# Opening phase of the trunk kernel: staging of the first weight pieces, queues and order of the opening loads, and the order of the first k tile's matmuls

A Trainium2 kernel in raw Bass, reviewed for correctness before it was run.

## The reference

~~~python
import math
import jax, jax.numpy as jnp
from jax import lax
import numpy as np
D_MODEL = 1024
BATCH = 1
SEQ = 512
DEPTH = 2
CHUNK = 64
Q_BLOCK = 128
N_HEADS = 8
QK_NOPE_DIM = 128
QK_ROPE_DIM = 64
V_HEAD_DIM = 128
Q_LORA_RANK = 512
KV_LORA_RANK = 256
ROPE_THETA = 10000.0
MAX_POS_OFFSET = 16384
CONV_WIDTH = 3
D_FF = ((8 * D_MODEL // 3 + 255) // 256) * 256
RMS_EPS = 1e-6
N_MLA_LAYERS = (DEPTH + 1) // 2
N_CONV_LAYERS = DEPTH // 2
MLA_IN_DIM = Q_LORA_RANK + KV_LORA_RANK + QK_ROPE_DIM
kernel_name = "hybrid_mla_shortconv_swiglu_trunk"
def rms_norm(x, g):
    xf = x.astype(jnp.float32)
    y = xf * lax.rsqrt(jnp.mean(xf * xf, axis=-1, keepdims=True) + RMS_EPS)
    return (y * g.astype(jnp.float32)).astype(x.dtype)
def rope_tables(positions):
    inv_freq = 1.0 / (ROPE_THETA ** (jnp.arange(0, QK_ROPE_DIM, 2, dtype=jnp.float32) / QK_ROPE_DIM))
    ang = positions.astype(jnp.float32)[..., None] * inv_freq
    return jnp.cos(ang), jnp.sin(ang)
def apply_rope(x, cos, sin):
    xf = x.astype(jnp.float32)
    x1, x2 = jnp.split(xf, 2, axis=-1)
    out = jnp.concatenate([x1 * cos - x2 * sin, x1 * sin + x2 * cos], axis=-1)
    return out.astype(x.dtype)
def chunk_causal_mla_attention(q_n, q_r, k_n, k_r, v):
    bsz, seq, h, _ = q_n.shape
    nb = seq // Q_BLOCK
    scale = 1.0 / math.sqrt(QK_NOPE_DIM + QK_ROPE_DIM)
    qn_b = q_n.reshape(bsz, nb, Q_BLOCK, h, QK_NOPE_DIM).transpose(1, 0, 2, 3, 4)
    qr_b = q_r.reshape(bsz, nb, Q_BLOCK, h, QK_ROPE_DIM).transpose(1, 0, 2, 3, 4)
    k_chunk = jnp.arange(seq) // CHUNK
    def one_block(args):
        qn, qr, blk = args
        q_chunk = (blk * Q_BLOCK + jnp.arange(Q_BLOCK)) // CHUNK
        s = (jnp.einsum('bqhd,bkhd->bhqk', qn, k_n).astype(jnp.float32)
             + jnp.einsum('bqhd,bkd->bhqk', qr, k_r).astype(jnp.float32)) * scale
        mask = k_chunk[None, :] <= q_chunk[:, None]
        s = jnp.where(mask[None, None], s, jnp.float32(-1e30))
        p = jax.nn.softmax(s, axis=-1).astype(v.dtype)
        return jnp.einsum('bhqk,bkhd->bqhd', p, v)
    out = lax.map(one_block, (qn_b, qr_b, jnp.arange(nb)))
    return out.transpose(1, 0, 2, 3, 4).reshape(bsz, seq, h, V_HEAD_DIM)
def mla_mixer(h, positions, w_in, g_cq, g_ckv, w_uq, w_ukv, w_o):
    bsz, seq, _ = h.shape
    proj = h @ w_in
    c_q = proj[..., :Q_LORA_RANK]
    c_kv = proj[..., Q_LORA_RANK:Q_LORA_RANK + KV_LORA_RANK]
    k_r = proj[..., Q_LORA_RANK + KV_LORA_RANK:]
    c_q = rms_norm(c_q, g_cq)
    c_kv = rms_norm(c_kv, g_ckv)
    q = (c_q @ w_uq).reshape(bsz, seq, N_HEADS, QK_NOPE_DIM + QK_ROPE_DIM)
    q_n, q_r = q[..., :QK_NOPE_DIM], q[..., QK_NOPE_DIM:]
    kv = (c_kv @ w_ukv).reshape(bsz, seq, N_HEADS, QK_NOPE_DIM + V_HEAD_DIM)
    k_n, v = kv[..., :QK_NOPE_DIM], kv[..., QK_NOPE_DIM:]
    cos, sin = rope_tables(positions)
    q_r = apply_rope(q_r, cos[:, :, None, :], sin[:, :, None, :])
    k_r = apply_rope(k_r, cos, sin)
    attn = chunk_causal_mla_attention(q_n, q_r, k_n, k_r, v)
    return attn.reshape(bsz, seq, N_HEADS * V_HEAD_DIM) @ w_o
def short_conv_mixer(h, w_in, conv_w, w_out):
    bcx = h @ w_in
    b_gate = bcx[..., :D_MODEL]
    c_gate = bcx[..., D_MODEL:2 * D_MODEL]
    xp = bcx[..., 2 * D_MODEL:]
    u = c_gate * xp
    u_conv = lax.conv_general_dilated(
        u, conv_w[:, None, :].astype(u.dtype), window_strides=(1,),
        padding=[(CONV_WIDTH - 1, 0)], dimension_numbers=('NWC', 'WIO', 'NWC'),
        feature_group_count=D_MODEL)
    return (b_gate * u_conv) @ w_out
def swiglu(h, w_gate, w_up, w_down):
    return (jax.nn.silu(h @ w_gate) * (h @ w_up)) @ w_down
def setup_inputs(seed: int = 0) -> dict:
    key = jax.random.key(seed)
    ks = jax.random.split(key, 24)
    def w(k, shape, fan_in):
        return jax.random.normal(k, shape, jnp.float32) * (fan_in ** -0.5)
    def gain(k, shape):
        return 1.0 + 0.05 * jax.random.normal(k, shape, jnp.float32)
    x = jax.random.normal(ks[0], (BATCH, SEQ, D_MODEL), jnp.float32)
    offset = jax.random.randint(ks[1], (BATCH, 1), 0, MAX_POS_OFFSET, dtype=jnp.int32)
    positions = (offset + jnp.arange(SEQ, dtype=jnp.int32)[None, :]).astype(jnp.int32)
    L_a, L_b = N_MLA_LAYERS, N_CONV_LAYERS
    return {
        "x": x,
        "positions": positions,
        "mla_norm": gain(ks[2], (L_a, D_MODEL)),
        "mla_w_in": w(ks[3], (L_a, D_MODEL, MLA_IN_DIM), D_MODEL),
        "mla_g_cq": gain(ks[4], (L_a, Q_LORA_RANK)),
        "mla_g_ckv": gain(ks[5], (L_a, KV_LORA_RANK)),
        "mla_w_uq": w(ks[6], (L_a, Q_LORA_RANK, N_HEADS * (QK_NOPE_DIM + QK_ROPE_DIM)), Q_LORA_RANK),
        "mla_w_ukv": w(ks[7], (L_a, KV_LORA_RANK, N_HEADS * (QK_NOPE_DIM + V_HEAD_DIM)), KV_LORA_RANK),
        "mla_w_o": w(ks[8], (L_a, N_HEADS * V_HEAD_DIM, D_MODEL), N_HEADS * V_HEAD_DIM),
        "conv_norm": gain(ks[9], (L_b, D_MODEL)),
        "conv_w_in": w(ks[10], (L_b, D_MODEL, 3 * D_MODEL), D_MODEL),
        "conv_w": w(ks[11], (L_b, CONV_WIDTH, D_MODEL), CONV_WIDTH),
        "conv_w_out": w(ks[12], (L_b, D_MODEL, D_MODEL), D_MODEL),
        "ffn_norm": gain(ks[13], (DEPTH, D_MODEL)),
        "ffn_w_gate": w(ks[14], (DEPTH, D_MODEL, D_FF), D_MODEL),
        "ffn_w_up": w(ks[15], (DEPTH, D_MODEL, D_FF), D_MODEL),
        "ffn_w_down": w(ks[16], (DEPTH, D_FF, D_MODEL), D_FF),
        "final_norm": gain(ks[17], (D_MODEL,)),
    }
def reference(x, positions, mla_norm, mla_w_in, mla_g_cq, mla_g_ckv, mla_w_uq,
              mla_w_ukv, mla_w_o, conv_norm, conv_w_in, conv_w, conv_w_out,
              ffn_norm, ffn_w_gate, ffn_w_up, ffn_w_down, final_norm):
    h = x
    for i in range(DEPTH):
        j = i // 2
        if i % 2 == 0:
            h = h + mla_mixer(rms_norm(h, mla_norm[j]), positions, mla_w_in[j],
                              mla_g_cq[j], mla_g_ckv[j], mla_w_uq[j], mla_w_ukv[j], mla_w_o[j])
        else:
            h = h + short_conv_mixer(rms_norm(h, conv_norm[j]), conv_w_in[j],
                                     conv_w[j], conv_w_out[j])
        h = h + swiglu(rms_norm(h, ffn_norm[i]), ffn_w_gate[i], ffn_w_up[i], ffn_w_down[i])
    return rms_norm(h, final_norm)
_drawn_inputs = setup_inputs
def setup_inputs(seed=0):
    import zlib
    import numpy as np
    out = dict(_drawn_inputs(seed))
    spreads = {}
    factors = {'mla_norm': 3.256,
     'mla_g_cq': 5.611,
     'mla_g_ckv': 3.639,
     'ffn_norm': 3.196,
     'conv_norm': 4.398}
    for name, (base, spread) in spreads.items():
        noise = np.random.default_rng([zlib.crc32(name.encode()), seed]).standard_normal(out[name].shape)
        drawn = base * np.exp(spread * noise) if base else spread * noise
        out[name] = __import__('jax').numpy.asarray(drawn.astype(out[name].dtype))
    for name, factor in factors.items():
        out[name] = (out[name] * factor).astype(out[name].dtype)
    return out
~~~

## The kernel before

This version passed the check below.

Parts that the change does not touch are left out, as marked.

~~~python
from collections import Counter
from contextlib import ExitStack, contextmanager
import math
import numpy as np
import concourse.bass as bass
from concourse import mybir
F32 = mybir.dt.float32
F32R = mybir.dt.float32r
I32 = mybir.dt.int32
ALU = mybir.AluOpType
ACT = mybir.ActivationFunctionType
AX_X = mybir.AxisListType.X
ds = bass.ds
P = 128
SEQ = 512
TOK = SEQ // P
D = 1024
KD = D // P
HEADS, NOPE, ROPE, VDIM = 8, 128, 64, 128
QRANK, KVRANK = 512, 256
KQ, KKV = QRANK // P, KVRANK // P
D_FF = (8 * D // 3 + 255) // 256 * 256
KF = D_FF // P
CONV = 3
EPS = 1e-6
SCALE = 1.0 / math.sqrt(NOPE + ROPE)
HALF = ROPE // 2
SLOT = KD * 2 * P
PAIRS = HEADS // 2
DOWN_K = [range(0, 8), range(8, 16), range(16, KF)]
UQ_N = KQ * 2 * (NOPE + ROPE)
UKV_N = KKV * 2 * (NOPE + VDIM)
DOWN_N = [len(ks) * 2 * P for ks in DOWN_K]
DOWN_AHEAD = (DOWN_N * 3)[2:8]
LAST_K = [range(0, 8), range(8, 14), range(14, KF)]
LAST_ORDER = [(0, 1, 2)] * 2 + [(0, 2, 1)] * 2
LAST_N = [len(LAST_K[i]) * 2 * P for order in LAST_ORDER for i in order]
VEC_ROWS = [("mla_norm", KD), ("mla_g_cq", KQ), ("mla_g_ckv", KKV), ("ffn_norm0", KD), ("conv_norm", KD),
            ("ffn_norm1", KD), ("final_norm", KD), ("conv_w", CONV * KD)]
VEC = {}
for _name, _rows in VEC_ROWS:
    VEC[_name] = sum(r for _, r in VEC_ROWS[:len(VEC)])
N_VEC = sum(r for _, r in VEC_ROWS)
FREQ, SIGN, HALF_PI, HEAD_MASK = N_VEC, N_VEC + 1, N_VEC + 2, N_VEC + 3
N_COLS = N_VEC + 5
PT_STEP = 3 * P
QN, QR = 0, 2 * SEQ
KN = QR + SEQ
VV = KN + 2 * SEQ
PT = [VV + TOK * 2 * VDIM, VV + TOK * 2 * VDIM + TOK * PT_STEP + P]
MASK_K = PT[0]
MID_TILES = -(-(PT[1] + TOK * PT_STEP) // SEQ)
CKV = (HEADS - KKV) * SEQ
K_PAIRS = KD // 2
HT = SEQ // 2
BLOCK = K_PAIRS * P
X_B11, X_B12, X_B21, X_B22, X_T1, X_T2, X_T3, X_T4, X_FORMS = range(9)
X_PAIR = X_FORMS * HT
TILE_BYTES = SEQ * 4
PHASE = 256
PLACE = 32
SUMS_AT = [0, 6 * TILE_BYTES]
FORMS_AT = 12 * TILE_BYTES + PLACE
INNER_AT = FORMS_AT + 2 * K_PAIRS * X_PAIR * 4
INNER_HI_AT = PLACE
HELD = 5
MIXER_IN_AT = 2 * MID_TILES * TILE_BYTES + PLACE
MID_AT = [i * MID_TILES * TILE_BYTES + PLACE for i in range(2)]
TAIL_HI_AT, TAIL_LO_AT = ([FORMS_AT + n * TILE_BYTES for n in at] for at in ((10, 14, 2, 6), (12, 0, 4, 8)))
MIX_AT = INNER_AT + 2 * KD * TILE_BYTES
CONV_AT = HEAD_OUT_AT = (INNER_AT, INNER_AT + KD * TILE_BYTES)
SIN_AT, SQ_AT, *SECOND_AT, SOFTMAX_AT = (INNER_AT + (2 * KD + i) * TILE_BYTES for i in range(5))
ARENA = INNER_AT + KF * TILE_BYTES
INNER_TAIL_AT = [FORMS_AT + n * TILE_BYTES for n in (10, 18)]
DOWN_SUMS_AT = [FORMS_AT + n * TILE_BYTES for n in (26, 29)]
PI_BELOW = 3.1415925
ROUND = 1.5 * 2.0 ** 23
FIRST_K = ((0, 1), (1, 2), (2, 3), (3, 5), (5, KD))
FIRST_N = 3 * P
FIRST_PIECES = [(int(k0 >= 5), (k0 - 5 * (k0 >= 5)) * FIRST_N, (k1 - 5 * (k0 >= 5)) * FIRST_N) for k0, k1 in FIRST_K]
WARM_UP = 13
MASKED = -float(2.0 ** 93)
Q_BANKS, K_BANKS, V_BANKS, TURNED, HEAD_BANKS = (4, 5, 6), (1, 2), (4, 5), ((7, 0, 1, 3), (7, 0, 6, 0)), (3, 7)
LATENT_BANKS, KEY_BANK, CQ_BANKS = (4, 5), 6, (1, 2, 0, 3)
W_O_BANKS, DOWN_BANKS, CONV_OUT_BANKS = ((4, 5), (2, 6)), ((4, 5), (6, 7)), ((0, 1), (2, 3))
GATE_BANK, UP_BANK = 4, 0
LEFT_BANKS, HALF_BANKS = (4, 5, 7, 6), (7, 5)
ROUND_USES = dict(b0=5, b1=4, b2=3, b3=4, b4=2, b5=2, b6=2, b7=3)
PROB = [[h * 1280 + x for x in (0, 128, 384, 768)] for h in range(2)]
def two_pi_parts():
    rest, parts = 2 * math.pi, []
    for _ in range(2):
        exponent = math.floor(math.log2(rest))
        unit = 2.0 ** (exponent - 11)
        parts.append(math.floor(rest / unit) * unit)
        rest -= parts[-1]
    return parts + [rest]
class Tally:
    def __init__(self):
# ... lines 100 to 108 left out
    def loop(self, engine, rounds, **per):
# ... lines 110 to 115 left out
        self.here, self.per, self.i = Counter(), {}, None
def wait(engine, semaphore, count):
    if not (isinstance(count, int) and count == 0):
        engine.wait_ge(semaphore, count)
def turned_view(t, h, qi):
    c0 = PT[h] + qi * P
    return t[:, c0:c0 + TOK * PT_STEP].rearrange("p (j c) -> p j c", j=TOK)[:, 0:qi + 1, 0:P]
def build(nc, x, head_in, positions, weights_in, out):
    with ExitStack() as ctx:
        def sb(name, cols, dt=F32):
            return ctx.enter_context(nc.sbuf_tensor(name, [P, cols], dt))
        def sem(name):
            return ctx.enter_context(nc.semaphore(name))
# ... lines 129 to 134 left out
        assert (nc.sbuf_base - arena_at) % PHASE == 0
        def placed(name, at, cols, dt=F32R):
            return nc.alloc_sbuf_tensor_at(name, [P, cols], dt, offset=arena_at + at)
        a_hi, a_lo = (placed(n, MIXER_IN_AT + i * KD * TILE_BYTES, KD * SEQ) for i, n in enumerate(("a_hi", "a_lo")))
# ... lines 139 to 153 left out
        DOWN_SUMS = tuple(placed(n, at, 3 * BLOCK) for n, at in zip(("down_s_hi", "down_s_lo"), DOWN_SUMS_AT))
# ... lines 155 to 159 left out
        w_hi, w_lo = ([t[:, PLACE // 4 + i * SLOT:PLACE // 4 + (i + 1) * SLOT] for t in split_slots] for i in range(2))
        work = sb("work", 6 * SEQ)
        cos = sb("cos", SEQ)
        rstd = sb("rstd", SEQ)
        acc = sb("acc", SEQ)
        ident, ones = sb("ident", P), sb("ones", P)
        row_max, exp_bias, row_sum, row_inv = (placed(n, SOFTMAX_AT + 32 * i, 8, F32)
                                               for i, n in enumerate(("row_max", "exp_bias", "row_sum", "row_inv")))
        (token_rms, token_sum, x_scale, x_scale2, latent_sum, latent_rms, latent_scale, query_sum, query_scale) = (
            numbers[:, k * TOK:(k + 1) * TOK] for k in range(9))
        eps, act_scratch = numbers[:, 9 * TOK:9 * TOK + 1], numbers[:, 9 * TOK + 1:9 * TOK + 2]
        bank = [ctx.enter_context(nc.psum_tensor(f"bank{b}", [P, SEQ], F32)) for b in range(8)]
        A, MID, HEAD_OUT = (a_hi, a_lo), (mid_hi, mid_lo), (oo_hi, oo_lo)
        CONV_IN, INNER, X = (u_hi, u_lo), (inner_hi, inner_lo), (x_hi, x_lo)
        TAIL_FORMS = list(zip(tail_hi, tail_lo))
        LATENT = tuple(t[:, CKV:CKV + KKV * SEQ] for t in HEAD_OUT)
        def tile(t, m, n=SEQ):
            return t[:, m * SEQ:m * SEQ + n]
        x_tokens = [work[:, j % 3 * D:(j % 3 + 1) * D] for j in range(TOK)]
        query_squares = [acc[:, :], sq[:, :], work[:, 3 * SEQ:4 * SEQ], work[:, 4 * SEQ:5 * SEQ]]
        def piece(t, i):
            s, c0, c1 = FIRST_PIECES[i]
            return t[s][:, c0:c1]
        def final_x(m):
            return raw[m // TOK][:, m % TOK * SEQ:(m % TOK + 1) * SEQ]
        top, bottom_ = cos[:, :], work[:, 3 * SEQ:4 * SEQ]
        def half_of(t, h):
            return t[:, h * HT:(h + 1) * HT]
        def y_half(j, half):
            return xT[:, j * D + half * SEQ:j * D + (half + 1) * SEQ]
        sums = work[:, 0:3 * BLOCK]
        rstd2 = tile(work, 3)
        mix_b, mix_y, mix_u = ([tile(mix, w + b) for b in range(2)] for w in (0, 2, 4))
        copies = [[t[:, g * HT:(g + 1) * HT] for t in (work[:, 5 * SEQ:6 * SEQ], acc, cos)] for g in range(2)]
        def gate_half(m, half):
            return work[:, (3 + m) * SEQ + half * HT:(3 + m) * SEQ + (half + 1) * HT]
        def gain(name, m):
            return vec[:, ds(m + VEC[name], 1)] if not isinstance(m, int) else vec[:, VEC[name] + m:VEC[name] + m + 1]
        SWAPPED = ((slice(0, ROPE), slice(ROPE, P)), (slice(ROPE, P), slice(0, ROPE)))
        OWN, OTHER = ([[slice(half + g * HALF, half + (g + 1) * HALF) for half in (0, ROPE)] for g in order] for order in ((0, 1), (1, 0)))
        def tap(t, m):
            return vec[:, VEC["conv_w"] + t * KD + m:VEC["conv_w"] + t * KD + m + 1]
# ... lines 202 to 251 left out
        left_ready, right_ready = sem("left_ready"), sem("right_ready")
        out_stored = sem("out_stored")
        formed = [sem(f"formed{s}") for s in range(2)]
        sums_hi = [sem(f"sums_hi{s}") for s in range(2)]
        sums_split = [sem(f"sums_split{s}") for s in range(2)]
        product_done = {n: sem(f"product{n}_done") for n in (1, 2, 3, 5, 6)}
        product_copied = sem("product_copied")
        x_scaled, x_formed, x_hi_made, x_split = sem("x_scaled"), sem("x_formed"), sem("x_hi_made"), sem("x_split")
        inner_formed, inner_tail_high, inner_split = sem("inner_formed"), sem("inner_tail_high"), sem("inner_split")
        part_summed, u_made = sem("part_summed"), sem("u_made")
        gate_scaled, result_added = sem("gate_scaled"), sem("result_added")
        inner_ready = sem("inner_ready")
        step = sem("step")
        own = sem("own")
        block = ctx.enter_context(nc.Block())
        @block.sync
        def _(sp):
            T = Tally()
            def load_x(i):
                cols = slice(N_COLS + FIRST_K[i][0] * SEQ if i else 0, N_COLS + FIRST_K[i][1] * SEQ)
                sp.dma_start(head[:, cols], head_in[:, cols]).then_inc(x_loaded[i], 16)
            def load(s, c, n=SLOT):
                wait(sp, w_split[s], T.add(f"slot{s}") - 1)
                sp.dma_start(raw[s][:, 0:n].rearrange("p (o n) -> p o n", o=1),
                             weights_in[ds(c, 1), :, 0:n].rearrange("o p n -> p o n")).then_inc(raw_loaded[s], 16)
            def loads(c0, rounds, sizes):
                per = len(sizes)
                with T.loop(sp, rounds, slot0=per // 2, slot1=per // 2) as i:
                    for k, n in enumerate(sizes):
                        load(k % 2, i * per + (c0 + k), n)
                return c0 + rounds * per
            def load_piece(i):
                sl, c0, c1 = FIRST_PIECES[i]
                sp.dma_start(piece(raw, i), weights_in[sl, :, c0:c1]).then_inc(piece_loaded[i], 16)
            for i in range(len(FIRST_K)):
                load_piece(i)
                load_x(i)
            T.add("slot0")
            T.add("slot1")
            load(0, 2)
            for j in range(TOK):
                if j == 3:
                    sp.wait_ge(tokens_squared, 1)
                sp.dma_start(x_tokens[j], x[j * P:(j + 1) * P, :]).then_inc(tokens_loaded[j], 16)
            for c, n in [(3, SLOT), (4, UQ_N), (5, UKV_N)]:
                load(c % 2, c, n)
            c = loads(6, PAIRS - 1, [UQ_N, UKV_N])
            c = loads(c, 2, [SLOT] * 2)
            for layer in range(2):
                c = loads(c, KF // 2, [SLOT] * 2)
                if layer == 0:
                    c = loads(c, 2, DOWN_N * 2)
                    c = loads(c, 8, [SLOT] * 2)
            for k, n in enumerate(LAST_N):
                load(k % 2, c + k, n)
            for j in range(TOK - 1):
                sp.wait_ge(left_ready, j + 1)
                sp.wait_ge(right_ready, j + 1)
                sp.dma_start(out[j * P:(j + 1) * P, :], xT[:, j * D:(j + 1) * D]).then_inc(out_stored, 16)
            for half, ready in ((1, right_ready), (0, left_ready)):
                sp.wait_ge(ready, TOK)
                sp.dma_start(out[(TOK - 1) * P:, half * SEQ:(half + 1) * SEQ], y_half(TOK - 1, half)).then_inc(out_stored, 16)
            sp.wait_ge(out_stored, 16 * (TOK + 1))
        @block.gpsimd
        def _(pool):
            pool.wait_ge(piece_hi, 4)
            pool.dma_start(sin[:, :].bitcast(I32), positions.partition_broadcast(P)).then_inc(positions_loaded, 16)
            n = [0]
# ... lines 320 to 340 left out
            for h in range(2):
                pool.wait_ge(key_ready, h + 1)
                rows = OTHER[h][0]
                pool.tensor_copy(tile(a_lo, KQ + KKV + h)[rows, :], mid_lo[rows, MASK_K:MASK_K + SEQ]).then_inc(key_masked, 1)
                pool.wait_ge(key_masked, h + 1)
            pool.wait_ge(rope_ready, 1)
            for m in range(2, KQ):
                add_query_squares(m)
            def split(s, n=SLOT):
                pool.wait_ge(hi_split[s], T.add(f"slot{s}") - 1)
                pool.tensor_tensor(w_lo[s][:, 0:n], raw[s][:, 0:n], w_hi[s][:, 0:n], ALU.subtract).then_inc(w_split[s], 1)
            T = Tally()
            T.add("slot0", 3)
# ... lines 354 to 362 left out
        def _(pe):
            T = Tally()
            def open_bank(b):
                wait(pe, drained[b], T.add(f"b{b}") - 1)
            def taken(b):
                pe.wait_ge(drained[b], T.now(f"b{b}"))
            def product(o, lhs, rhs, start, stop):
                pe.matmul(o, lhs[0], rhs[0], start=start, stop=False, skip_group_check=True)
                pe.matmul(o, lhs[0], rhs[1], start=False, stop=False, skip_group_check=True)
                return pe.matmul(o, lhs[1], rhs[0], start=False, stop=stop, skip_group_check=True)
            def slot(s, c0):
                return w_hi[s][:, c0:c0 + P], w_lo[s][:, c0:c0 + P]
            def operand(buf, k):
# ... lines 376 to 379 left out
            def chunk(s, banks, buf, ks=range(KD), first=True, last=True, ready=None, n0=0):
                pe.wait_ge(w_split[s], T.add(f"slot{s}"))
                if first:
                    for b in banks:
                        open_bank(b)
                k_tiles(s, banks, buf, ks, first, last, ready, n0).then_inc(chunk_done[s], 1)
            def k_tiles(s, banks, buf, ks, first, last, ready=None, n0=0):
                for n, k in enumerate(ks):
                    if ready is not None and buf is X:
                        pe.wait_ge(x_split, ready + k // 2 * 2 + 1)
                    elif ready is not None:
                        pe.wait_ge(operand_ready, ready + k + 1)
                    for m, b in enumerate(banks):
                        mm = product(bank[b][:, :], slot(s, ((n0 + n) * len(banks) + m) * P), operand(buf, k),
# ... lines 394 to 401 left out
                open_bank(b)
                for j in range(TOK):
                    mm = pe.matmul(bank[b][:, j:j + 1], squares[:, j * P:(j + 1) * P], ones[:, 0:1], start=True, stop=True)
                mm.then_inc(stat_summed, 1)
            def spread(b, diagonals):
                open_bank(b)
                for j in range(TOK):
                    pe.wait_ge(token_scales, T.add("scales"))
                    mm = pe.matmul(bank[b][:, j * P:(j + 1) * P], ones[:, :], diagonals[:, j * P:(j + 1) * P], start=True, stop=True)
                mm.then_inc(rms_spread, 1)
            pe.wait_ge(ones_made, 1)
            for _ in range(WARM_UP):
                pe.matmul(bank[7][:, 0:P], ones[:, :], ones[:, :], start=True, stop=True)
            T.add("slot0")
            T.add("slot1")
            first_banks = [*LATENT_BANKS, KEY_BANK]
            for b in first_banks:
                open_bank(b)
            for i, (k0, k1) in enumerate(FIRST_K):
                s, c0, _ = FIRST_PIECES[i]
                pe.wait_ge(piece_split[i], 1)
                mm = k_tiles(s, first_banks, A, range(k0, k1), k0 == 0, k1 == KD, 0, n0=c0 // FIRST_N)
                if i >= 3:
                    mm.then_inc(chunk_done[s], 1)
            pe.wait_ge(w_split[0], T.add("slot0"))
            for b in CQ_BANKS[:2]:
                open_bank(b)
            k_tiles(0, CQ_BANKS[:2], A, range(2), True, False)
            pe.wait_ge(latent_added, 1)
            token_stat(7, acc)
            k_tiles(0, CQ_BANKS[:2], A, range(2, 6), False, False, n0=2)
            spread(7, sq)
            spread(0, acc)
            k_tiles(0, CQ_BANKS[:2], A, range(6, KD), False, True, n0=6).then_inc(chunk_done[0], 1)
            pe.wait_ge(w_split[1], T.add("slot1"))
            for b in CQ_BANKS[2:]:
                open_bank(b)
# ... lines 439 to 473 left out
            def scores():
# ... lines 475 to 478 left out
                for h in range(2):
                    pe.wait_ge(drained[Q_BANKS[h]], queries[h])
                    pe.wait_ge(drained[K_BANKS[h]], keys[h])
                    for qi in range(TOK):
                        L = (qi + 1) * P
# ... lines 484 to 489 left out
                        pe.matmul(o, second_qr, tile(a_lo, KQ + KKV + h, L), start=False, stop=True,
                                  skip_group_check=True).then_inc(scores_done, 1)
            def turn(h, tiles):
                for qi in tiles:
# ... lines 494 to 501 left out
            def heads(turned, values_taken):
                for b, n in values_taken:
                    pe.wait_ge(drained[b], n)
                for h, o in enumerate(HEAD_BANKS):
# ... lines 506 to 512 left out
                    mm.then_inc(head_done, 1)
            pe.wait_ge(w_split[0], T.add("slot0"))
            query(0, 2, query_latents)
            query(0, 0)
            query(0, 1)
            pe.wait_ge(w_split[1], T.add("slot1"))
            pe.wait_ge(operand_ready, made + KKV)
            made += KKV
            key(1, 0)
# ... lines 522 to 528 left out
            with T.loop(pe, PAIRS - 1, slot0=1, slot1=1, rope=1, second=4, probs=8, **ROUND_USES):
                values_taken = [(b, T.now(f"b{b}")) for b in V_BANKS]
                scores()
                pe.wait_ge(w_split[0], T.add("slot0"))
                query(0, 2)
                query(0, 0)
                turned0 = turn(0, range(TOK))
                query(0, 1)
                turned1 = turn(1, (0, 1))
                pe.wait_ge(w_split[1], T.add("slot1"))
                key(1, 0)
                turned1 += turn(1, (2, 3))
# ... lines 541 to 552 left out
            early, half = range(HEADS - 2), (HEADS - 2) // 2
            pe.wait_ge(w_split[0], T.add("slot0"))
            output(0, 0, early)
            turn(0, (0, 1))
            output(0, 1, early)
            turned0 = turn(0, (2, 3))
            pe.wait_ge(w_split[1], T.add("slot1"))
            output(1, 0, early[:half])
            turned1 = turn(1, (0, 1))
# ... lines 562 to 581 left out
            def inner_block(k, form):
                buf, c = (INNER, (LAST_K[2][0] + 2 * k) * SEQ + form * HT) if form < X_T1 else (
                    (inner_tail_hi, inner_tail_lo), k * 2 * SEQ + (form - X_T1) * HT)
                return tuple(t[:, c:c + HT] for t in buf)
            def winograd(s, b0, x_of=x_block, sums_of=None):
                p, q, r, t = b0, b0 + 1, b0 + 2, b0 + 3
                def block_product(b, weights, block, form, start):
# ... lines 589 to 593 left out
                blocks, block_sums = (block_hi[s], block_lo[s]), sums_of or (s_hi[s], s_lo[s])
                pe.wait_ge(w_split[s], T.add(f"slot{s}"))
                for b in range(b0, b0 + 4):
                    open_bank(b)
# ... lines 598 to 608 left out
            def last_tiles(s, banks, ks, ready=None):
                pe.wait_ge(w_split[s], T.add(f"slot{s}"))
                for m, b in enumerate(banks):
                    for n, k in enumerate(ks):
                        if ready is not None and m == 0:
                            pe.wait_ge(operand_ready, ready + k + 1)
                        mm = product(bank[b][:, :], slot(s, (n * 2 + m) * P), operand(INNER, k), False, n == len(ks) - 1)
                    mm.then_inc((tile_summed, chunk_done[s])[m], 1)
# ... lines 617 to 621 left out
            def last_pair(s, b, ks, ends):
                pe.wait_ge(w_split[s], T.add(f"slot{s}"))
                if ks[0] == 0:
                    open_bank(b)
# ... lines 626 to 637 left out
            def ffn(made, last=False):
# ... lines 639 to 646 left out
                def down_chunk(c):
# ... lines 648 to 650 left out
                    else:
                        pe.wait_ge(w_split[c % 2], T.add(f"slot{c % 2}"))
                        for m, b in enumerate(banks):
                            for n, k in enumerate(ks):
                                if c < 3 and m == 0:
                                    pe.wait_ge(operand_ready, made + k + 1)
                                mm = product(bank[b][:, :], slot(c % 2, (n * 2 + m) * P), operand(INNER, k), False, k == KF - 1)
                            mm.then_inc((tile_summed, chunk_done[c % 2])[m], 1)
# ... lines 659 to 688 left out
            for s, ks in ((0, range(6)), (1, range(2))):
                pe.wait_ge(w_split[s], T.add(f"slot{s}"))
                for b in CONV_OUT_BANKS[s]:
                    open_bank(b)
# ... lines 693 to 706 left out
            def turn_right(h):
                for j in range(2 * h, 2 * h + 2):
                    open_bank(j)
                for m in range(KD // 2, KD):
                    pe.wait_ge(weighted, m + 1 + (h if m == KD - 1 else 0))
                    for j in range(2 * h, 2 * h + 2):
                        c = (m - KD // 2) * P
# ... lines 714 to 734 left out
        def _(act):
            T = Tally()
            def split(s, n=SLOT):
                k = T.add(f"slot{s}")
                act.wait_ge(raw_loaded[s], (k - 1) * 16)
                act.wait_ge(chunk_done[s], k - 1)
                act.activation(w_hi[s][:, 0:n], raw[s][:, 0:n], ACT.Copy).then_inc(hi_split[s], 1)
            def rms(b, width):
                act.wait_ge(stat_summed, T.add("stat"))
# ... lines 744 to 746 left out
                act.activation(token_rms[:, :], bank[b][:, 0:TOK], ACT.Sqrt, bias=eps[:, 0:1], scale=1.0 / width).then_inc(drained[b], 1)
            def take(dst, src, scale=1.0):
                act.activation(dst, src, ACT.Copy, scale=scale).then_inc(hi_taken, 1)
            def square(src, dst, ring):
                if ring:
                    wait(act, squares_added, max(0, T.add("added") - ring))
                act.activation(dst, src, ACT.Square).then_inc(squared, 1)
            def banks_used(uses):
                for b, n in uses.items():
                    T.add(b, n)
            def take_x(ms):
                for m in ms:
                    for i, (m0, _) in enumerate(FIRST_K):
                        if m == m0:
                            act.wait_ge(x_loaded[i], 16)
                    take(tile(a_hi, m), tile(xT, m), gain("mla_norm", m))
            def first_split(i):
                act.wait_ge(piece_loaded[i], 16)
                act.activation(piece(w_hi, i), piece(raw, i), ACT.Copy).then_inc(piece_hi, 1)
            def idle_sqrt():
                act.activation(act_scratch[:, :], eps[:, :], ACT.Sqrt)
            act.wait_ge(ones_made, 1)
            idle_sqrt()
            for i, ks in enumerate(FIRST_K):
                first_split(i)
                take_x(range(*ks))
            T.add("slot0")
            T.add("slot1")
            split(0)
            def token_squares(js):
                for j in js:
                    act.wait_ge(tokens_loaded[j], 16)
                    act.activation(x_tokens[j], x_tokens[j], ACT.Square, accum_out=token_sum[:, j:j + 1]).then_inc(tokens_squared, 1)
            token_squares(range(TOK - 1))
            act.wait_ge(chunk_done[1], 1)
            for b, squares in zip(LATENT_BANKS, (acc, sq)):
                act.activation(squares[:, :], bank[b][:, :], ACT.Square).then_inc(latent_squared, 1)
            token_squares([TOK - 1])
            act.wait_ge(tokens_squared, TOK)
            act.activation(token_rms[:, :], token_sum[:, :], ACT.Sqrt, bias=eps[:, 0:1], scale=1.0 / D).then_inc(rms_done, 1)
            act.wait_ge(drained[7], T.add("b7"))
            act.activation(latent_rms[:, :], latent_sum[:, :], ACT.Sqrt, bias=eps[:, 0:1], scale=1.0 / KVRANK).then_inc(rms_done, 1)
            split(1)
            act.wait_ge(rms_spread, 1)
            act.activation(sq[:, :], bank[7][:, :], ACT.Copy).then_inc(drained[7], 1)
            act.wait_ge(rms_spread, 2)
            act.activation(rstd[:, :], bank[0][:, :], ACT.Copy).then_inc(drained[0], 1)
            act.wait_ge(angles_ready, 1)
            act.activation(sin[:, :], cos[:, :], ACT.Sin, scale=vec[:, SIGN:SIGN + 1]).then_inc(trig_done, 1)
# ... lines 796 to 827 left out
            def queries(s):
                for h in range(2):
                    if h == 0:
                        act.wait_ge(first_query_done, T.add("query"))
                    else:
                        act.wait_ge(chunk_done[s], T.now(f"slot{s}"))
                    take(tile(mid_hi[:, QN:], h), bank[Q_BANKS[h]][:, :])
            def values(s):
                act.wait_ge(chunk_done[s], T.now(f"slot{s}"))
                for h, b in enumerate(V_BANKS):
                    take(tile(mid_hi[:, VV:], h), bank[b][:, :])
# ... lines 839 to 844 left out
            def normalised(h):
                for qi in range(TOK):
                    act.wait_ge(inverse_ready, T.add("inverse"))
                    k, pr = h * TOK + qi, work[:, PROB[h][qi]:PROB[h][qi] + (qi + 1) * P]
                    act.activation(pr, pr, ACT.Copy, scale=row_inv[:, k:k + 1]).then_inc(probs_ready, 1)
            def turned(h, tiles):
                for qi in tiles:
# ... lines 852 to 857 left out
            def second_queries():
                for h in range(2):
                    for rows in OWN[h]:
                        act.activation(second[h][rows, :], tile(work, 5)[rows, :], ACT.Copy).then_inc(second_ready, 1)
            rotary_queries()
            queries(0)
# ... lines 864 to 897 left out
            def conv_scaled(k):
                if k > 1:
                    act.wait_ge(x_split, T.now("x") + k - 1)
                for h in range(2):
                    act.activation(tile(conv_form[k % 2], h), tile(xT, 2 * k + h), ACT.Copy, scale=gain("conv_norm", 2 * k + h)).then_inc(x_scaled, 1)
                T.add("scaled", 2)
            def conv_tail_hi(k):
                act.wait_ge(x_formed, T.add("formed_x"))
                act.activation(tail_hi[k][:, :], conv_form[k % 2][:, 2 * SEQ:X_PAIR], ACT.Copy).then_inc(x_hi_made, 1)
            def conv_operands(c):
                ks = {9: (0, 1), 10: (2,), 11: (3,)}.get(c, ())
# ... lines 909 to 927 left out
            def x_operands(k, banks, norm, split_next):
                buf, half = x_form[k % 2], X_PAIR // 2
                def part_hi(n):
                    cols = slice(k * X_PAIR + n * half, k * X_PAIR + (n + 1) * half)
                    act.activation(x_hi[:, cols], buf[:, n * half:(n + 1) * half], ACT.Copy).then_inc(x_hi_made, 1)
                if k < K_PAIRS - 1:
                    split_next()
                if k > 1:
                    act.wait_ge(x_split, T.now("x") + 2 * (k - 1))
                for h, b in enumerate(banks):
                    act.wait_ge(drained[b], T.add(f"b{b}"))
                    act.activation(tile(buf, h), tile(xT, 2 * k + h), ACT.Copy, scale=gain(norm, 2 * k + h)).then_inc(x_scaled, 1)
                act.wait_ge(x_scaled, T.add("scaled", 2))
                part_hi(0)
# ... lines 942 to 952 left out
            def blocks_hi(s):
                k = T.add(f"slot{s}")
                act.wait_ge(formed[s], T.add(f"formed{s}"))
                act.wait_ge(chunk_done[s], k - 1)
                act.activation(block_hi[s][:, :], raw[s][:, :], ACT.Copy).then_inc(hi_split[s], 1)
            def sums_hi_of(s, dst=None):
                act.activation((dst or s_hi[s])[:, :], sums, ACT.Copy).then_inc(sums_hi[s], 1)
            def copy(g, n):
                b = (GATE_BANK, UP_BANK)[g] + (n == 5)
                act.wait_ge(product_done[n], T.add(f"p{n}"))
                act.activation(copies[g][(1, 5, 6).index(n)], bank[b][:, 0:HT], ACT.Copy).then_inc(product_copied, 1)
            def copy_last(g, s):
                b = (GATE_BANK, UP_BANK)[g]
# ... lines 966 to 1006 left out
            def down_copies_of(s):
                for n in (1, 5, 6):
                    down_copy(n)
                act.wait_ge(chunk_done[s], T.now(f"slot{s}"))
                act.activation(down_copies["last"], bank[0][:, 0:HT], ACT.Copy).then_inc(drained[0], 1)
            def last_down():
                split(0)
                split(1)
                for k in range(K_PAIRS):
                    cols = slice(k * 2 * SEQ, (k + 1) * 2 * SEQ)
                    act.wait_ge(inner_formed, k + 1)
                    act.activation(inner_tail_hi[:, cols], inner_tail[:, cols], ACT.Copy).then_inc(inner_tail_high, 1)
                split(0, LAST_N[1])
                pair_squares(0)
# ... lines 1021 to 1077 left out
            def taps(m):
                for b in range(2):
                    act.wait_ge(u_made, m + b + 1)
                    act.activation(mix_y[b], mix_u[b], ACT.Copy, scale=tap(CONV - 1, m + b)).then_inc(taps_started, 1)
            for c in range(0, 12, 3):
                s = c % 2
# ... lines 1084 to 1108 left out
            def right(j):
                act.wait_ge(token_scaled, j // 2 + 1)
                act.wait_ge(right_turned, j + 1)
                act.activation(y_half(j, 1), bank[j][:, :], ACT.Copy, scale=query_scale[:, j:j + 1]).then_inc(right_ready, 1)
            half_square(0)
            half_rms(0)
# ... lines 1115 to 1121 left out
        def _(v):
            T = Tally()
# ... lines 1124 to 1131 left out
            def ready(instruction):
                instruction.then_inc(operand_ready, 1)
                T.add("operand")
            def all_ready():
                v.wait_ge(operand_ready, T.now("operand"))
            def landed(*banks):
                for b in banks:
                    v.wait_ge(drained[b], T.now(f"b{b}"))
            def done(s):
                v.wait_ge(chunk_done[s], T.now(f"slot{s}"))
            def split(s, n=SLOT):
                v.wait_ge(hi_split[s], T.add(f"slot{s}") - 1)
                v.tensor_tensor(w_lo[s][:, 0:n], raw[s][:, 0:n], w_hi[s][:, 0:n], ALU.subtract).then_inc(w_split[s], 1)
            def at(t, m):
                return t[:, ds(m * SEQ, SEQ)]
# ... lines 1147 to 1153 left out
            def clear_acc():
                wait(v, squares_added, T.now("added"))
                do(v.memset(acc[:, :], 0.0))
                settle()
            def add_squares(buffers):
                for buf in buffers:
                    wait(v, squares_added, T.now("added"))
                    v.wait_ge(squared, T.add("squared"))
                    T.add("added")
# ... lines 1163 to 1169 left out
            def taken():
                v.wait_ge(hi_taken, T.add("taken"))
            def lo(dst, src, hi):
                return v.tensor_tensor(dst, src, hi, ALU.subtract)
# ... lines 1174 to 1180 left out
                    else:
                        do(part)
                settle()
                v.tensor_tensor(dst, dst, tmp, ALU.add).then_inc(rotated, 1)
                T.add("rotated")
            def diagonals(dst, scale):
                for j in range(TOK):
                    v.tensor_scalar(dst[:, j * P:(j + 1) * P], ident[:, :], scale[:, j:j + 1], None, ALU.mult).then_inc(token_scales, 1)
            def small(instruction):
                do(instruction)
                settle()
            v.memset(eps[:, :], EPS)
            v.memset(ones[:, :], 1.0).then_inc(ones_made, 1)
            mask_k = mid_lo[:, MASK_K:MASK_K + SEQ]
            for t in (*second, mask_k):
                v.memset(t[:, :].bitcast(F32), 0.0).then_inc(masks_cleared, 1)
            def first_split(i):
                v.wait_ge(piece_hi, i + 1)
                v.tensor_tensor(piece(w_lo, i), piece(raw, i), piece(w_hi, i), ALU.subtract).then_inc(piece_split[i], 1)
            def x_rest(ms):
                for m in ms:
                    taken()
                    ready(v.scalar_tensor_tensor(tile(a_lo, m), tile(xT, m), gain("mla_norm", m), tile(a_hi, m).bitcast(F32),
                                                 ALU.mult, ALU.subtract))
            for i, ks in enumerate(FIRST_K):
                first_split(i)
                x_rest(range(*ks))
            T.add("slot0")
            T.add("slot1")
            angle, turns = cos[:, :], sin[:, :]
            def less_turns(unit):
                do(v.tensor_scalar(turns, angle, 1.0 / (2 * math.pi * unit), ROUND, ALU.mult, ALU.add))
                settle()
                do(v.tensor_scalar(turns, turns, ROUND, None, ALU.subtract))
                settle()
                for part in two_pi_parts():
                    do(v.scalar_tensor_tensor(angle, turns, -part * unit, angle, ALU.mult, ALU.add))
# ... lines 1218 to 1307 left out
            def key_take():
                taken()
                lo(tile(work, 2), tile(work, 1), tile(a_hi, KQ + KKV)).then_inc(key_rest, 1)
            v.wait_ge(masks_cleared, 3)
            for h in range(2):
# ... lines 1313 to 1373 left out
            def x_forms(k):
# ... lines 1375 to 1381 left out
                settle()
                v.tensor_tensor(t4, b21, t2, ALU.subtract).then_inc(x_formed, 1)
            def conv_forms(k):
                b11, b12, b21, b22, t1, t2, t3, t4 = (conv_form[k % 2][:, n * HT:(n + 1) * HT] for n in range(X_FORMS))
# ... lines 1386 to 1390 left out
                settle()
                v.tensor_tensor(t4, b21, t2, ALU.subtract).then_inc(x_formed, 1)
            def conv_tail_rest(k):
                v.wait_ge(x_hi_made, T.add("x"))
# ... lines 1395 to 1786 left out
def kernel(**inputs):
# ... lines 1788 to 1797 left out
    constants = np.stack([np.tile(freq, P // HALF), np.repeat([1, -1], P // 2), np.full(P, math.pi / 2),
                          np.tile(np.repeat([1, 0], HALF), 2), np.tile(np.repeat([0, 1], HALF), 2)])
# ... lines 1800 to 1808 left out
    args = {n: nc.dram_tensor(n, a.shape, mybir.dt.from_np(a.dtype), kind="ExternalInput").ap() for n, a in arrays.items()}
    out = nc.dram_tensor("out", (SEQ, D), F32, kind="ExternalOutput").ap()
# ... lines 1811 to 1814 left out
~~~

## The change

The change shortens the time before the TensorEngine has real work. The first weight pieces land in a staging area over the still unused `mid_hi`, so both `raw` slots are free at once and chunks 2 and 3 can load without waiting for the pieces to be split. The first two column ranges of `head` are issued from the ScalarE queue beside the weight pieces on the sync queue. The first k tile's three split products are issued term by term over the three banks, each term waiting only for the operands it reads.

~~~diff
--- before.py
+++ after.py
@@ -77,8 +77,9 @@
 ROUND = 1.5 * 2.0 ** 23
 FIRST_K = ((0, 1), (1, 2), (2, 3), (3, 5), (5, KD))
 FIRST_N = 3 * P
 FIRST_PIECES = [(int(k0 >= 5), (k0 - 5 * (k0 >= 5)) * FIRST_N, (k1 - 5 * (k0 >= 5)) * FIRST_N) for k0, k1 in FIRST_K]
+X_BY_ACT = 2
 WARM_UP = 13
 MASKED = -float(2.0 ** 93)
 Q_BANKS, K_BANKS, V_BANKS, TURNED, HEAD_BANKS = (4, 5, 6), (1, 2), (4, 5), ((7, 0, 1, 3), (7, 0, 6, 0)), (3, 7)
 LATENT_BANKS, KEY_BANK, CQ_BANKS = (4, 5), 6, (1, 2, 0, 3)
@@ -174,13 +175,18 @@
         TAIL_FORMS = list(zip(tail_hi, tail_lo))
         LATENT = tuple(t[:, CKV:CKV + KKV * SEQ] for t in HEAD_OUT)
         def tile(t, m, n=SEQ):
             return t[:, m * SEQ:m * SEQ + n]
+        first_raw = placed("first_raw", MID_AT[0], KD * FIRST_N, F32)
         x_tokens = [work[:, j % 3 * D:(j % 3 + 1) * D] for j in range(TOK)]
         query_squares = [acc[:, :], sq[:, :], work[:, 3 * SEQ:4 * SEQ], work[:, 4 * SEQ:5 * SEQ]]
         def piece(t, i):
             s, c0, c1 = FIRST_PIECES[i]
             return t[s][:, c0:c1]
+        def loaded_piece(i):
+            return first_raw[:, FIRST_K[i][0] * FIRST_N:FIRST_K[i][1] * FIRST_N]
+        def x_columns(i):
+            return slice(N_COLS + FIRST_K[i][0] * SEQ if i else 0, N_COLS + FIRST_K[i][1] * SEQ)
         def final_x(m):
             return raw[m // TOK][:, m % TOK * SEQ:(m % TOK + 1) * SEQ]
         top, bottom_ = cos[:, :], work[:, 3 * SEQ:4 * SEQ]
         def half_of(t, h):
@@ -266,13 +272,12 @@
         block = ctx.enter_context(nc.Block())
         @block.sync
         def _(sp):
             T = Tally()
-            def load_x(i):
-                cols = slice(N_COLS + FIRST_K[i][0] * SEQ if i else 0, N_COLS + FIRST_K[i][1] * SEQ)
-                sp.dma_start(head[:, cols], head_in[:, cols]).then_inc(x_loaded[i], 16)
-            def load(s, c, n=SLOT):
-                wait(sp, w_split[s], T.add(f"slot{s}") - 1)
+            def load(s, c, n=SLOT, unused=False):
+                k = T.add(f"slot{s}")
+                if not unused:
+                    wait(sp, w_split[s], k - 1)
                 sp.dma_start(raw[s][:, 0:n].rearrange("p (o n) -> p o n", o=1),
                              weights_in[ds(c, 1), :, 0:n].rearrange("o p n -> p o n")).then_inc(raw_loaded[s], 16)
             def loads(c0, rounds, sizes):
                 per = len(sizes)
@@ -281,20 +286,24 @@
                         load(k % 2, i * per + (c0 + k), n)
                 return c0 + rounds * per
             def load_piece(i):
                 sl, c0, c1 = FIRST_PIECES[i]
-                sp.dma_start(piece(raw, i), weights_in[sl, :, c0:c1]).then_inc(piece_loaded[i], 16)
+                sp.dma_start(loaded_piece(i), weights_in[sl, :, c0:c1]).then_inc(piece_loaded[i], 16)
+            def load_tokens(j):
+                sp.dma_start(x_tokens[j], x[j * P:(j + 1) * P, :]).then_inc(tokens_loaded[j], 16)
             for i in range(len(FIRST_K)):
                 load_piece(i)
-                load_x(i)
+                if i >= X_BY_ACT:
+                    sp.dma_start(head[:, x_columns(i)], head_in[:, x_columns(i)]).then_inc(x_loaded[i], 16)
             T.add("slot0")
             T.add("slot1")
-            load(0, 2)
-            for j in range(TOK):
-                if j == 3:
-                    sp.wait_ge(tokens_squared, 1)
-                sp.dma_start(x_tokens[j], x[j * P:(j + 1) * P, :]).then_inc(tokens_loaded[j], 16)
-            for c, n in [(3, SLOT), (4, UQ_N), (5, UKV_N)]:
+            load(0, 2, unused=True)
+            for j in range(TOK - 1):
+                load_tokens(j)
+            load(1, 3, unused=True)
+            sp.wait_ge(tokens_squared, 1)
+            load_tokens(TOK - 1)
+            for c, n in [(4, UQ_N), (5, UKV_N)]:
                 load(c % 2, c, n)
             c = loads(6, PAIRS - 1, [UQ_N, UKV_N])
             c = loads(c, 2, [SLOT] * 2)
             for layer in range(2):
@@ -416,9 +425,16 @@
             T.add("slot1")
             first_banks = [*LATENT_BANKS, KEY_BANK]
             for b in first_banks:
                 open_bank(b)
-            for i, (k0, k1) in enumerate(FIRST_K):
+            terms = [((w_hi[0], a_hi), (piece_hi, hi_taken)), ((w_lo[0], a_hi), (piece_split[0],)),
+                     ((w_hi[0], a_lo), (operand_ready,))]
+            for n, ((w_of, x_of), needed) in enumerate(terms):
+                for semaphore in needed:
+                    pe.wait_ge(semaphore, 1)
+                for m, b in enumerate(first_banks):
+                    pe.matmul(bank[b][:, :], w_of[:, m * P:(m + 1) * P], tile(x_of, 0), start=n == 0, stop=False, skip_group_check=True)
+            for i, (k0, k1) in list(enumerate(FIRST_K))[1:]:
                 s, c0, _ = FIRST_PIECES[i]
                 pe.wait_ge(piece_split[i], 1)
                 mm = k_tiles(s, first_banks, A, range(k0, k1), k0 == 0, k1 == KD, 0, n0=c0 // FIRST_N)
                 if i >= 3:
@@ -761,11 +777,13 @@
                             act.wait_ge(x_loaded[i], 16)
                     take(tile(a_hi, m), tile(xT, m), gain("mla_norm", m))
             def first_split(i):
                 act.wait_ge(piece_loaded[i], 16)
-                act.activation(piece(w_hi, i), piece(raw, i), ACT.Copy).then_inc(piece_hi, 1)
+                act.activation(piece(w_hi, i), loaded_piece(i), ACT.Copy).then_inc(piece_hi, 1)
             def idle_sqrt():
                 act.activation(act_scratch[:, :], eps[:, :], ACT.Sqrt)
+            for i in range(X_BY_ACT):
+                act.dma_start(head[:, x_columns(i)], head_in[:, x_columns(i)]).then_inc(x_loaded[i], 16)
             act.wait_ge(ones_made, 1)
             idle_sqrt()
             for i, ks in enumerate(FIRST_K):
                 first_split(i)
@@ -1195,9 +1213,9 @@
             for t in (*second, mask_k):
                 v.memset(t[:, :].bitcast(F32), 0.0).then_inc(masks_cleared, 1)
             def first_split(i):
                 v.wait_ge(piece_hi, i + 1)
-                v.tensor_tensor(piece(w_lo, i), piece(raw, i), piece(w_hi, i), ALU.subtract).then_inc(piece_split[i], 1)
+                v.tensor_tensor(piece(w_lo, i), loaded_piece(i), piece(w_hi, i), ALU.subtract).then_inc(piece_split[i], 1)
             def x_rest(ms):
                 for m in ms:
                     taken()
                     ready(v.scalar_tensor_tensor(tile(a_lo, m), tile(xT, m), gain("mla_norm", m), tile(a_hi, m).bitcast(F32),
~~~

## The check

The check is the build for the chip, then a run in the instruction-level simulator with its race detector on. The run must end, and the outputs must be finite and agree with the reference within bounds. The ways it can end:

A. it passes
B. a data race: two accesses to the same memory (SBUF, PSUM or DRAM) that nothing orders, a PSUM bank conflict among them
C. a semaphore race: a wait that different increments can meet, or an increment or clear that is not ordered with a wait and can change what the wait sees
D. deadlock or hang: instructions wait on each other for ever, whether the build finds the cycle, the simulator stops, or the run times out
E. NaN or inf turns up in an output or on the way
F. wrong values: finite, but they differ from the reference by more than the check allows
G. a read of memory that was never written or still holds another tile's data, or an access out of bounds
H. the build refuses the kernel: no space, an operand or instruction that the hardware rules do not allow, or a check of the builder such as low-precision accumulation
I. the chip stops the program with an error

## The review, before the run

**Staging buffer over `mid_hi` (least trusted).** `first_raw` starts at `MID_AT[0]` = 32 and holds 8·384 = 3072 fp32, so it covers arena bytes 32 to 12320. That is `mid_hi` columns 0–3071: QN, QR, KN and half of VV.
- `mid_lo` starts at 28704, so the early `mask_k` memset does not touch it. `a_hi`/`a_lo` start at 57376, and `second`, `sin` and `sq` lie beyond `INNER_AT` = 90144. The sums at `SUMS_AT` belong to later phases.
- `raw`, the split slots and `work` are all live during attention beside `mid_hi`, so they cannot overlap it.
- The first visible `mid_hi` writes are ScalarE's `take(tile(mid_hi[:, QN:], h), ...)` after `first_query_done`. TensorE reaches the query only after `piece_split[0]` in `terms` and `piece_split[i]` for i = 1..4. Those follow every VectorE read of `first_raw`, and VectorE waited for `piece_hi`, so the ScalarE reads are covered too.
- The remaining risk is an unshown early write to `mid_hi`. Nothing shown suggests one.

**Shapes.** The pieces span 384, 384, 384, 768 and 1152 columns. `loaded_piece(i)` uses the same k range, so DMA, Copy and subtract sizes agree. Destinations in `w_hi`/`w_lo` are unchanged.

**`raw` without the wait.** Nothing writes or reads `raw` before `load(0, 2, unused=True)` and `load(1, 3, unused=True)`, because the pieces no longer go there. The tally still advances to 2 on each slot. `load(0, 4)` therefore waits for `w_split[0]` ≥ 2 and `load(1, 5)` for `w_split[1]` ≥ 2, as before. ScalarE's split waits for `raw_loaded[s]` ≥ 16, met by exactly one DMA, and for `chunk_done[s]` ≥ 1 before overwriting `w_hi[s]`. TensorE raises those after pieces 3 and 4, which in program order also cover piece 0.

**Token loads.** Tokens 0–2 now enter `work` without the indirect wait on `w_split[0]`. No shown instruction uses `work` earlier. Token 3 reuses token 0's columns and still follows `sp.wait_ge(tokens_squared, 1)`.

**`head` from the ScalarE queue.** Ranges 0 and 1 are issued once each by ScalarE and 2–4 by sync, so every `x_loaded[i]` gets one 16. The column ranges are unchanged, and range 0 includes the `vec` columns. ScalarE waits for `x_loaded[i]` before `take`, and VectorE reads `xT` and the gain after `taken()`. A plain same-dtype copy is legal on that queue.

**First k tile.** The old `product` formed hi·hi, hi·lo and lo·hi. The new `terms` form w_hi·a_hi, w_lo·a_hi and w_hi·a_lo, the same set in another order.
- `start=n == 0` starts each of banks 4, 5 and 6 once. These are separate banks, so no clear hits another group. The PSUM page of the Trainium skill says a start clears written-bits only in its own bank and quadrants.
- Later pieces have k0 ≥ 1, so `first` is False and they accumulate. The final piece still passes `k1 == KD`.
- Weight columns m·128 equal `slot(0, m * P)` with `n0` = 0.

**New waits.** The first `piece_hi` increment is piece 0's Copy. The first `hi_taken` increment is `take_x` for m = 0. The first `operand_ready` is `x_rest` for m = 0. `piece_hi` and `hi_taken` are raised by ScalarE in program order, so value 1 has one meaning. Concurrent writes to later pieces and x tiles use disjoint columns.

**Deadlock.** The opening piece and x DMAs wait for nothing. Sync's wait for `tokens_squared` depends on ScalarE, which needs `raw_loaded[0]`, the token loads and `chunk_done[0]`. All their DMAs are issued before that wait. No cycle.

**Build and numerics.** No new SBUF space or semaphores are needed. Dtypes match the neighbouring code, and only the fp32 addition order of one k tile changes.

A 0.91, B 0.04, C 0.01, D 0.01, E 0.005, F 0.01, G 0.005, H 0.01, I 0.00

Forecast: A.

## The result

The version passed the check. It also gave the right result on a Trainium2 chip.

## Which parts matter

Each of these was run through the same check:

- the change without its part at lines 420 to 420 (from `for i, (k0, k1) in enumerate(FIRST_K):`) of the kernel before: passed the check
- the change without its part at lines 765 to 1199 (from `act.activation(piece(w_hi, i), piece(raw, i), ACT.Copy).then_inc(piece`) of the kernel before: read memory that it had not written, or went out of bounds ("RuntimeError: Attempt to read data for sbuf tensor raw0 (id: 48) accessed memory that's uninitialized")

## Why

The opening k tiles keep their arithmetic. What moves is where the raw weights land and which waits come first, so ordering decides the case.

**Pieces and `raw`.** Every user of a raw piece moved together. The sync queue writes `loaded_piece(i)`, ScalarE copies from it, and VectorE subtracts from it. The second run with a part left out decides here. With the part starting at the ScalarE Copy removed, the check stopped at "Attempt to read data for sbuf tensor raw0 (id: 48) accessed memory that's uninitialized". The DMA filled `first_raw` while the old source was `raw`. `first_split(0)` stands before `take_x` on ScalarE, so this read comes first there, whatever else that range removed.

**The dropped wait.** `load(0, 2, unused=True)` and `load(1, 3, unused=True)` are safe only because no piece uses `raw` any more. The tally still advances: one from the explicit `T.add`, two at the load. The next pair, chunks 4 and 5, therefore still waits for `w_split` ≥ 2. Had the tally been skipped along with the wait, those loads would have waited for 1. If the pieces still lay in `raw`, the early loads could overwrite data ScalarE and VectorE were reading. Neither variant was run.

**The new overlap.** `first_raw` takes arena bytes 32 to 12320, `mid_hi` columns 0 to 3071. `MID_TILES` is 14, so `mid_lo` starts at 28704 and the early clearing of `mask_k` lies outside. The printed writes to `mid_hi` are later ScalarE takes. They follow query matmuls, which follow TensorE's waits on all five `piece_split` semaphores. VectorE raises each of those after its read of `first_raw`, and it had waited for ScalarE's `piece_hi`.

**Tile 0's matmuls.** The three terms are the old hi·hi, lo·hi and hi·lo products. `start=n == 0` opens each of banks 4, 5 and 6 once, and later pieces pass `k0 == 0` as False. The first term, on `w_hi` and `a_hi`, waits for both `piece_hi` and `hi_taken`; without the second it could read `a_hi` too early (not run). With the change to this loop left out, the check also passed, so the reordering is not needed for a right result.

**`head` on two queues.** Each `x_loaded[i]` receives 16 once: ranges 0 and 1 from ScalarE, 2 to 4 from sync. `take_x` waits on the semaphore of its own range, so no order between the queues is needed.

**Tokens.** Token 3 shares columns with token 0. It still follows `sp.wait_ge(tokens_squared, 1)`, and the loads of tokens 0 to 2 and of chunks 2 and 3 come before that wait in code. ScalarE's `split(0)` and its squares of tokens 0 to 2 therefore find their data issued, and no cycle forms there.

**Not settled.** No run isolates the `unused` flag, the ScalarE DMAs or the placement of `first_raw`. Writers of `mid_hi` on left-out lines, and the increment that brings `w_split` to 1, cannot be read here; only the passing check covers them. No timing is shown, so the gain is open.

## On a chip

The version also gave the right result on a Trainium2 chip, so the pass is confirmed for that run. The DMA page of the Trainium skill says transfers from different issuing engines share the same 16 DMA engines and that nothing orders DMAs across them, so another run may interleave the opening loads differently. For the ranges of `head` and the weight pieces, the printed code waits on the semaphore of each one and not on an order between the queues.

## The review in hindsight

The forecast was right. The deciding step was "Nothing writes or reads `raw` before `load(0, 2, unused=True)` and `load(1, 3, unused=True)`, because the pieces no longer go there", joined with the note that the DMA, Copy and subtract sizes agree under `loaded_piece(i)`. The run that put the old readers back on `raw`, and also dropped the ScalarE loads of `head`, failed on exactly that link.

The address arithmetic for `first_raw` and the chain from VectorE's reads through `piece_split` to the first visible `mid_hi` write covered the printed part of the place it trusted least. It said openly that an unshown early writer was the remaining risk. It also matched the three terms of tile 0 to the old product and checked the start flags; the run without that part shows either order is accepted. No real flaw decided anything.

## What to carry to other kernels

When a load is redirected to a staging buffer, list every reader of the old place and check that each moved: one part left on the old buffer gave an uninitialised read here. When a wait is dropped because a buffer is now free, check that the running count behind later waits still advances. When a staging buffer lies over a later tensor, work out both byte ranges and follow the semaphores from the last staging read to the first later write.
